# A change to a kernel

A Trainium2 kernel in raw Bass. Each change is traced through the code before it is run; then its result is given, and at the end why.

## The inputs

From the reference program:

~~~python
D_MODEL = 1024
BATCH = 1
SEQ = 128
DEPTH = 1
DEC_BATCH = 1
DEC_SEQ = 512
PAST_LEN = 128
GRID_W = 64
D_SSM = D_MODEL // 2
SSM_CH = 16
N_SSM_GROUPS = D_SSM // SSM_CH
SSM_STATE = 64
D_CONV = D_MODEL // 2
CONV_HEADS = 8
CONV_WIDTH = 3
D_MIX = D_SSM + D_CONV
D_IN = D_SSM + 3 * D_CONV
N_MOD = 6
PEER_HEADS = 8
PEER_NKEYS = 128
PEER_TOPK = 16
PEER_DQ = D_MODEL // 4
N_EXPERTS = PEER_NKEYS ** 2
TOKEN_BLOCK = 128
EPS = 1e-6
kernel_name = "hybrid_s5_shortconv_peer_diffusion_step"
~~~

The reference program's inputs, by name, type and shape:

~~~text
x_prompt: float32 [1, 128, 1024]
x_sample: float32 [1, 512, 1024]
state_ssm_re: float32 [1, 1, 2, 32, 64]
state_ssm_im: float32 [1, 1, 2, 32, 64]
c: float32 [1, 1024]
c_ctx: float32 [1024]
w_mod: float32 [1, 1024, 6144]
b_mod: float32 [1, 6144]
norm1_g: float32 [1, 1024]
norm2_g: float32 [1, 1024]
w_in: float32 [1, 1024, 2048]
lam_re: float32 [1, 2, 32, 64]
lam_im: float32 [1, 2, 32, 64]
log_dt: float32 [1, 2, 32]
b_re: float32 [1, 2, 32, 64, 16]
b_im: float32 [1, 2, 32, 64, 16]
c_re: float32 [1, 2, 32, 16, 64]
c_im: float32 [1, 2, 32, 16, 64]
d_skip: float32 [1, 512]
w_glu: float32 [1, 512, 512]
b_glu: float32 [1, 512]
conv_w: float32 [1, 3, 512]
conv_b: float32 [1, 512]
out_norm_g: float32 [1, 1024]
w_out: float32 [1, 1024, 1024]
w_query: float32 [1, 1024, 2048]
sub_keys: float32 [1, 2, 128, 128]
expert_u: float32 [1, 16384, 1024]
expert_v: float32 [1, 16384, 1024]
final_norm_g: float32 [1024]
~~~

## The kernel

This version passes the check below. Parts that the changes do not touch are left out, as marked.

~~~python
from contextlib import ExitStack
import concourse.bass as bass
from concourse import mybir
F32 = mybir.dt.float32
U32 = mybir.dt.uint32
I32 = mybir.dt.int32
ALU = mybir.AluOpType
ACT = mybir.ActivationFunctionType
AX = mybir.AxisListType
P = 128
D = 1024
KD = D // P
CTX = 128
# ... lines 14 to 18 left out
DC = D // 2
KS = DS // P
GC = 16
# ... lines 22 to 24 left out
Q = 8
NCC = CTX // Q
NCL = LAT // Q
NCH = NCC + NCL
NQ = 2 * NPAIR
NLAG = 2 * Q - 1
SEG = 16
NMOD = 6
NMT = NMOD * KD
MCH = 2
# ... lines 35 to 37 left out
DQ = 256
# ... lines 39 to 48 left out
COL_BMOD = 0
# ... lines 50 to 56 left out
NCOL = COL_OG + KD
# ... lines 58 to 67 left out
def build(nc, xT, condT, cols, w_mod, w_u, w_tiles, w_o, ssm, bc, dskip, skT, w_query, table, y_out, st_out, kfull):
    ctx = ExitStack()
    with ctx:
# ... lines 71 to 74 left out
        bank = [ctx.enter_context(nc.psum_tensor(f"bank{i}", [P, 512], F32)) for i in range(8)]
# ... lines 76 to 79 left out
        r2 = sb("r2", [P, 17408])
        def part(r, a, n):
            return r[:, a:a + n]
        hT = hT_r[:, :].rearrange("p (k t) -> p k t", k=KD)
        wms = [part(r2, 0, 2048), part(r2, 2048, 2048)] + [part(r1, 2048 * i, 2048) for i in range(4)] + [part(r1, 10496, 2048), part(r2, 13056, 2048)]
        wu = part(r2, 4096, 4096).rearrange("p (k m) -> p k m", k=KD)
        BP = [part(r, 0, 4096).rearrange("p (w q s c) -> p w q s c", w=4, q=8, s=Q) for r in (x_r, mix_r)]
        Bb = part(mix_r, 4096, 1024).rearrange("p (r q c) -> p r q c", r=2, q=NQ)
        dsk = part(x_r, 4096, 512)
        BPT = part(r1, 0, 8192).rearrange("p (q r n) -> p q r n", q=NQ, r=2)
        CP = part(r1, 8192, 9216).rearrange("p (r q j c) -> p r q j c", r=2, q=NQ, j=Q + 1)
# ... lines 91 to 97 stand in the diff
        sq = [part(r2, 16000, T), part(r2, 16640, T)]
        uT = part(r2, 12544, 2560).rearrange("p (s m c) -> p s m c", s=Q, m=KS)
        U = part(r2, 4096, NG * NCH).rearrange("p (g c) -> p g c", g=NG)
        Bd = part(r2, 15360, 2048).rearrange("p (r q c) -> p r q c", r=2, q=NQ)
        HH = part(r2, 8192, NCH * 64).rearrange("p (c r d q) -> p c r d q", c=NCH, r=2, d=2)
# ... lines 103 to 109 left out
        Hb = part(r1, 4096, 2048).rearrange("p (c r q) -> p c r q", c=NCL, r=2)
        Hbc = part(r1, 6144, 1024).rearrange("p (c r q) -> p c r q", c=TG, r=2)
        Yc = part(r1, 7168, 1024).rearrange("p (t x) -> p t x", t=Q)
        mixc = part(mix_r, 0, 1024).rearrange("p (k t) -> p k t", k=KD)
# ... lines 114 to 117 left out
        ccx = part(mix_r, 3584, 512).rearrange("p (k t) -> p k t", k=KS)
        cvx = part(mix_r, 4096, 512).rearrange("p (k t) -> p k t", k=KS)
        sqx = [part(mix_r, 4608, 512), part(mix_r, 3584, 512)]
        rcx = part(r2, 7680, 512)
# ... lines 122 to 124 left out
        wt = part(r2, 13312, 2048).rearrange("p (a k m) -> p a k m", a=2, k=KD)
        wtc = [part(x_r, 1024 * (i + 1), 1024).rearrange("p (k m) -> p k m", k=KD) for i in range(4)] + [wt[:, i, :, :] for i in range(2)]
# ... lines 127 to 129 left out
        woB = part(x_r, 1024, 4096).rearrange("p (m k c) -> p m k c", m=4, k=KD)
# ... lines 131 to 135 left out
        wqa = part(mix_r, 1024, 2048).rearrange("p (k m) -> p k m", k=KD)
# ... lines 137 to 153 left out
        ident = sb("ident", [P, P])
        ones = sb("ones", [P, P])
        headones = sb("headones", [P, P])
# ... lines 157 to 162 left out
        colv = sb("colv", [P, NCOL])
        condr = sb("condr", [P, KD, 2])
        cond = sb("cond", [P, KD, TG])
        modT = sb("modT", [P, NMT, 2])
        modrow = sb("modrow", [P, 2, MCH * P])
# ... lines 168 to 172 left out
        AR = sb("AR", [P, 2, NQ])
        AI = sb("AI", [P, 2, NQ])
        fin = sb("fin", [P, 2, NQ])
        sk = sb("sk", [P, 2, NKEY])
        eps_c = sb("eps_c", [P, 1])
        frs = sb("frs", [P, P])
        rsx = rnx = frs[:, :]
        small = sb("small", [P, 4])
# ... lines 181 to 195 left out
        ld_wob = sem("ld_wob")
        ld_xc = sem("ld_xc")
        ld_xl = sem("ld_xl")
        ld_wq0 = sem("ld_wq0")
        ld_wq = sem("ld_wq")
        wtg_in = sem("wtg_in")
# ... lines 202 to 205 left out
        mod_tr = sem("mod_tr")
        mod_free = sem("mod_free")
        mod_ready = sem("mod_ready")
        bp_ready = sem("bp_ready")
        bpt_mm = sem("bpt_mm")
        bpt_ev = sem("bpt_ev")
        cp_ready = sem("cp_ready")
        p9_ready = sem("p9_ready")
        bb_ready = sem("bb_ready")
        bd_ready = sem("bd_ready")
# ... lines 216 to 222 left out
        xs_ready = sem("xs_ready")
        h_ready = sem("h_ready")
        u_mm = sem("u_mm")
# ... lines 226 to 229 left out
        m_mm = sem("m_mm")
# ... lines 231 to 236 left out
        scan_lat = sem("scan_lat")
        hbc_ready = sem("hbc_ready")
        hb_ready = sem("hb_ready")
        zc_mm = sem("zc_mm")
        ccx_ev = sem("ccx_ev")
        chx_ev = sem("chx_ev")
        cvx_ev = sem("cvx_ev")
# ... lines 244 to 250 left out
        sqc_ready = sem("sqc_ready")
        sqc_used = sem("sqc_used")
        rms_c = sem("rms_c")
# ... lines 254 to 274 left out
        dve_seq = sem("dve_seq")
# ... lines 276 to 310 left out
        wtc_in = [sem(f"wtc_in{i}") for i in range(6)]
# ... lines 312 to 314 left out
        NALL = NBLK * HEADS
        NQC = 2 * HEADS
# ... lines 317 to 326 stand in the diff
        @block.sync
        def _(sp):
            w_mod_v = w_mod.rearrange("(k p) m -> p k m", p=P)
            def load_mod(n):
                if n >= 8:
                    sp.wait_ge(mod_mm, n - 7 if n < 10 else n - 1)
                slot = n if n < 8 else n % 2
# ... lines 334 to 341 stand in the diff
            for j in range(4):
                sp.dma_start(hT[:, 2 * j:2 * j + 2, :], xT[:, 2 * j:2 * j + 2, :]).then_inc(ld_x[j], 16)
# ... lines 344 to 347 left out
            sp.dma_start(dsk[0:NCH, :], dskip).then_inc(ld_dsk, 16)
# ... lines 349 to 351 left out
            sp.wait_ge(bpt_mm, 13)
            sp.dma_start(xtc, xT[:, :, 0:CTX]).then_inc(ld_xc, 16)
            sp.wait_ge(d_mm, 1)
            for q in range(4):
                load_conv_ctx(q)
# ... lines 357 to 381 stand in the diff
                if u == 1:
                    sp.wait_ge(yl_mm, 4)
# ... lines 384 to 388 left out
                sp.dma_start(wqb, w_query[:, :, h * DQ:(h + 1) * DQ]).then_inc(ld_wq, 16)
            def load_conv_lat(n):
                sp.wait_ge(zl_mm, 2 * n + 2 if n < 2 else n + 3)
                sp.dma_start(wt[:, n % 2, :, :], w_tiles[n]).then_inc(wtl_in[n % 2], 16)
            def load_out_lat(m):
                sp.wait_ge(zol_mm, m - 3)
                sp.dma_start(woA[:, m - 4, :, :], w_o[:, m, :, :]).then_inc(wol_in[m - 4], 16)
# ... lines 396 to 417 left out
        def _(pe):
            mm = nc.tensor.matmul
            turn = nc.tensor.transpose
            def mod_slab(n):
                stage, k = n // KD, n % KD
                slot = n if n < 8 else n % 2
                pe.wait_ge(wm_in[slot], 16 if n < 8 else ((n - 8) // 2 + 2) * 16)
                if k == 0 and stage:
                    pe.wait_ge(mod_free, 2 * stage)
                for h in range(2):
                    for a in range(4):
                        last = mm(bank[6 + h][TG * a:TG * a + TG, 0:CW], cond[:, k, :], wms[slot][:, (4 * h + a) * CW:(4 * h + a + 1) * CW],
                                  start=(k == 0), stop=(k == KD - 1))
                last.then_inc(mod_mm, 1)
            def mod_turn(stage):
# ... lines 433 to 441 stand in the diff
                mm(bank[4][:, :], ones[:, :], sq[k % 2][:, CTX:T], start=(k == 0), stop=(k == KD - 1))
                mm(bank[5][:, 0:CTX], ones[:, :], sq[k % 2][:, 0:CTX], start=(k == 0), stop=(k == KD - 1)).then_inc(sq_used, 1)
            pe.wait_ge(silu_done, 1)
            for n in range(KD):
# ... lines 446 to 452 stand in the diff
                    pe.wait_ge(bpt_ev, x - 1)
                else:
# ... lines 455 to 463 stand in the diff
                for m in range(KS):
                    last = mm(bank[m][:, :], wu[:, k, m * P:(m + 1) * P], hT[:, k, CTX:T], start=(k == 0), stop=(k == KD - 1))
                    if k == KD - 1:
                        last.then_inc(u_mm, 1)
            def u_select(a):
                for s in range(Q):
                    for j in range(4):
                        if a and s == 0:
                            pe.wait_ge(us_ev, j + 1)
                        row = slice(TG * j, TG * j + TG)
                        col32 = slice(s // 2 * TG, s // 2 * TG + TG)
# ... lines 475 to 505 stand in the diff
            turn_input(13)
# ... lines 507 to 517 stand in the diff
                    pe.wait_ge(s_ev, g - 1)
                for j in range(2):
                    q = 2 * g + j
                    for r in range(2):
                        for a in range(2):
# ... lines 523 to 530 stand in the diff
            for d in range(2):
# ... lines 532 to 542 left out
            for a in range(2):
# ... lines 544 to 552 left out
                last.then_inc(m_mm, 1)
            mod_slab(20)
            mod_slab(21)
            def conv_ctx(r):
# ... lines 557 to 571 stand in the diff
                for term in range(5):
                    r = (term - 1) // 2
                    for a in range(2):
                        for j in range(4):
                            g = 8 * j + 2 * i + a
                            pr = g // 2
# ... lines 578 to 584 left out
                            else:
                                last = mm(out[0:NCC], Hbc[half, 0:NCC, r, pr], CP[half, r, NPAIR + pr, 0:Q, :].rearrange("p j c -> p (j c)"),
# ... lines 587 to 601 stand in the diff
                for k in range(KS):
                    last = mm(bank[5][:, m * P:(m + 1) * P], wt[:, m // 2, (m % 2) * KS + k, :], gTc[:, k, :], start=(k == 0), stop=(k == KS - 1))
            last.then_inc(zgc_mm, 1)
            def y_lat(n, i):
                for term in range(5):
                    r = (term - 1) // 2
                    for a in range(2):
                        for h in range(2):
                            g = 8 * (2 * n + h) + 2 * i + a
                            pr = g // 2
                            half = slice(64 * a, 64 * a + 64)
                            out = bank[YBANK[n][a]][64 * h:64 * h + 64, i * P:(i + 1) * P]
                            if term == 0:
                                last = mm(out, U[:, g, NCC:NCH], M[:, g, :], start=True, stop=False)
                            elif term % 2:
                                last = mm(out, HH[half, NCC:NCH, r, 0, pr], CP[half, r, pr, 1:Q + 1, :].rearrange("p j c -> p (j c)"),
                                          start=False, stop=False)
                            else:
                                last = mm(out, Hb[half, :, r, pr], CP[half, r, NPAIR + pr, 0:Q, :].rearrange("p j c -> p (j c)"),
                                          start=False, stop=(term == 4))
                        if i == 3 and term == 4:
                            last.then_inc(yl_mm, 1)
            def out_ctx(first, ks, ready):
                pe.wait_ge(mixc_ready, ready)
                for m in range(KD):
                    w = (woA if m < 4 else woB)[:, m % 4, :, :]
                    for k in ks:
                        last = mm(bank[3 + m // 4][:, (m % 4) * P:(m % 4 + 1) * P], w[:, k, :], mixc[:, k, :],
# ... lines 630 to 642 stand in the diff
                pe.wait_ge(sqc_ready, 3 + h)
# ... lines 644 to 649 stand in the diff
                    pe.wait_ge(sc_ev, u)
                else:
                    pe.wait_ge(ld_wq0, 16)
# ... lines 653 to 703 left out
            def turn_hidden(b, tg):
                at = HID[b % 2][tg % 2]
# ... lines 706 to 736 left out
            def latent_front(n):
# ... lines 738 to 794 left out
                for m in {37: (0, 1), 38: (2, 3), 40: (4,), 42: (5,), 44: (6,), 46: (7,)}.get(n, ()):
# ... lines 796 to 798 left out
                    mm(bank[6][:, :], ones[:, :], sql[m % 2], start=(m == 0), stop=(m == KD - 1)).then_inc(sql_used, 1)
# ... lines 800 to 810 stand in the diff
            turn_y(0)
# ... lines 812 to 845 left out
        def _(act):
# ... lines 847 to 857 left out
            for k in range(KD):
# ... lines 859 to 861 left out
                A(sq[k % 2], hT[:, k, :], ACT.Square).then_inc(sq_ready, 1)
            act.wait_ge(sq_used, KD)
            A(rs[:, 0:CTX], bank[5][:, 0:CTX], ACT.Sqrt, scale=1.0 / D, bias=eps_c[:, 0:1])
            A(rs[:, CTX:T], bank[4][:, :], ACT.Sqrt, scale=1.0 / D, bias=eps_c[:, 0:1]).then_inc(rms_act, 2)
            def mod_rows(stage):
                for h in range(2):
                    act.wait_ge(mod_mm, KD * (stage + 1))
                    if stage:
                        act.wait_ge(mod_tr, 2 * stage - 1 + h)
                    A(modrow[:, h, :], bank[6 + h][:, 0:CW], ACT.Copy).then_inc(mod_row, 1)
            def modulate(shift, k, c, lo, hi):
# ... lines 873 to 910 stand in the diff
            A(dcol[:, :], bank[3][:, 0:4], ACT.Copy).then_inc(act_seq, 1)
# ... lines 912 to 917 left out
            act.wait_ge(bp_ready, 2)
            for g in range(16):
                d, pr = g // 8, (g % 8) * 2
                act.wait_ge(s_mm, g + 1)
                for r in range(2):
                    src = bank[4 + g % 2][:, 0:4 * NCH].rearrange("p (q r c) -> p c r q", q=2, r=2)[:, :, r, :]
                    if d == 0:
                        last = A(HH[:, 1:NCH, r, 0, pr:pr + 2], src[:, 0:NCH - 1, :], ACT.Copy)
                    else:
                        A(HH[:, NCC:0:-1, r, 1, pr:pr + 2], src[:, 0:NCC, :], ACT.Copy)
                        last = A(HH[:, NCH - 1:NCC:-1, r, 1, pr:pr + 2], src[:, NCC + 1:NCH, :], ACT.Copy)
                last.then_inc(s_ev, 1)
            for n in range(8):
# ... lines 931 to 960 stand in the diff
                  bank[YBANK[n][a]][:, :].rearrange("p (i t c) -> p t i c", i=4, t=Q), ACT.Gelu_apprx_tanh).then_inc(yl_gelu, 1)
            for h in range(2):
                act.wait_ge(x1c_ready, h + 1)
                act.wait_ge(sqc_used, 2 - h)
                A(sqx[h], xtc[:, 4 * h:4 * h + 4, :].rearrange("p k t -> p (k t)"), ACT.Square).then_inc(sqc_ready, 1)
            act.wait_ge(sqc_used, 3)
            A(rnx, bank[1][:, 0:P], ACT.Sqrt, scale=1.0 / D, bias=eps_c[:, 0:1]).then_inc(rms_c, 1)
            act.wait_ge(mod_ready, 2)
            act.wait_ge(xsc_ready, 1)
            for k in range(KD):
                modulate(3, k, 0, 0, CTX).then_inc(h_ready, 1)
            def take_q(u):
                act.wait_ge(q_mm, u + 1)
                A(qT.rearrange("p h t -> p (h t)"), bank[2][:, 0:DQ], ACT.Copy).then_inc(q_ev, 1)
            def take_scores(u):
# ... lines 976 to 978 left out
                A(sc.rearrange("p h t -> p (h t)"), bank[2][:, DQ:2 * DQ], ACT.Copy).then_inc(sc_ev, 1)
            def take_q_lat(u, h):
                act.wait_ge(lq_mm, 2 * (u - HEADS) + h + 1)
                A(qTl[:, h, :], bank[2 + h][:, :], ACT.Copy).then_inc(lq_ev, 1)
            def take_scores_lat(u):
# ... lines 984 to 987 left out
                A(sc.rearrange("p h t -> p (h t)"), bank[2][:, 0:DQ], ACT.Copy).then_inc(sc_ev, 1)
            def exps(t):
                act.wait_ge(cand_ready, t + 1)
                A(e16, top, ACT.Exp, bias=small[:, 0:1], accum_out=small[:, 1:2]).then_inc(exp_done, 1)
# ... lines 992 to 994 left out
            def take_hidden(b, tg):
# ... lines 996 to 998 left out
                at = HID[b % 2][tg % 2]
# ... lines 1000 to 1022 left out
            def latent_front(n):
                if 1 <= n < 5:
                    m = n - 1
                    act.wait_ge(zl_mm, m + 1)
                    A(mixl[:, m, :], bank[4 + m % 2][:, :], ACT.Sigmoid, bias=col(COL_BGLU + m)).then_inc(sgl_ev, 1)
# ... lines 1028 to 1030 left out
                if n == 8:
                    act.wait_ge(sql_used, 4)
                    A(rsl, bank[6][:, :], ACT.Sqrt, scale=1.0 / DS, bias=eps_c[:, 0:1]).then_inc(rms_l, 1)
                for i in range(KS):
                    c = 4 + 6 * i
                    if n == c + 2:
                        act.wait_ge(zl_mm, KS + 3 * i + 1)
                        act.wait_ge(cbl_ev if i else glul_ev, i if i else KS)
                        A(ccl, bank[4][:, :], ACT.Copy).then_inc(ccl_ev, 1)
# ... lines 1040 to 1042 left out
                    if n == c + 9:
                        act.wait_ge(sql_used, KS + 1 + i)
                        act.wait_ge(mixl_ready, 1 + i)
                        A(rsl, bank[6][:, :], ACT.Sqrt, scale=1.0 / (DC // 8), bias=eps_c[:, 0:1]).then_inc(rms_l, 1)
# ... lines 1047 to 1049 left out
                if n == 47:
                    act.wait_ge(sql_used, 2 * KD)
                    A(rsl, bank[6][:, :], ACT.Sqrt, scale=1.0 / D, bias=eps_c[:, 0:1]).then_inc(rms_l, 1)
                if 50 <= n < 53:
                    act.wait_ge(xsl_ready, n - 49)
                    for k in range(3 * (n - 50), min(3 * (n - 50) + 3, KD)):
# ... lines 1056 to 1063 stand in the diff
                    gelu_lat(n, a)
            take_hidden(0, 0)
# ... lines 1066 to 1107 left out
        def _(dve):
            V = nc.vector
            link = Chain(dve, dve_seq)
            tt, ts, stt = V.tensor_tensor, V.tensor_scalar, V.scalar_tensor_tensor
# ... lines 1112 to 1126 left out
            ts(sv[:, 4, :], sv[:, 4, :], PI_IN, -PI_IN, ALU.min, ALU.max).then_inc(ssm_dve, 1)
# ... lines 1128 to 1142 left out
                n *= 2
            link(*[V.tensor_copy(P9r[:, j, :, :], P9[:, Q - j, :, :]) for j in range(Q + 1)])
# ... lines 1145 to 1151 stand in the diff
            link(V.reciprocal(sv[:, 2, :], sv[:, 1, :]))
            im = P9[:, 1, 1, :]
# ... lines 1154 to 1162 left out
            V.tensor_copy(sv[:, 9, :], sv[:, 4, :]).then_inc(bb_ready, 1)
            dve.wait_ge(rms_act, 2)
            link(V.reciprocal(rs, rs))
            for k in range(KD):
                tt(hT[:, k, :], hT[:, k, :], rs, ALU.mult).then_inc(xs_ready, 1)
            def chunk_inputs(n):
                d, h = n // 2, n % 2
                if n >= 2:
# ... lines 1171 to 1199 stand in the diff
            ct = tv.rearrange("p (q j c) -> p q j c", q=4, j=Q + 1)
            for q4 in range(CP_POOL, NQ, 4):
                q = slice(q4, q4 + 4)
                J = Q + 1
                w = P9 if q4 < NPAIR else P9r
                pw = [w[:, :, r, q].rearrange("p s (q a) -> p q s a", a=1).broadcast_to([P, 4, J, GC]) for r in range(2)]
                cv = [bcs[:, 2 + r, q, :].rearrange("p q (a c) -> p q a c", a=1).broadcast_to([P, 4, J, GC]) for r in range(2)]
                o = [CP[:, r, q, :, :] for r in range(2)]
                link(tt(o[0], pw[0], cv[0], ALU.mult), tt(ct, pw[1], cv[1], ALU.mult))
# ... lines 1209 to 1218 stand in the diff
                x, o = slice(n - 1, n), slice(n, 2 * n)
                xr, xi = (v[:, x, :].broadcast_to([P, n, NQ]) for v in (PR, PI))
# ... lines 1221 to 1225 left out
            def lag_blocks():
                zero = (Q - 1) * GC
                dst = Ksb[:, :, zero:zero + GC]
# ... lines 1229 to 1233 left out
                tt(dst, dst, dm[:, :, :], ALU.add).then_inc(k_ev, 1)
            NJ = NCH // SEG
            step_a = part(mix_r, 0, 64).rearrange("p (j r x) -> p j r x", j=1, r=2)
            step_b = part(mix_r, 64, 64).rearrange("p (j r x) -> p j r x", j=1, r=2)
            many_a = part(r2, 15360, 256).rearrange("p (j r x) -> p j r x", j=NJ - 1, r=2)
            many_b = part(r2, 15616, 256).rearrange("p (j r x) -> p j r x", j=NJ - 1, r=2)
            seg = HHs.rearrange("p (j i) r x -> p j i r x", i=SEG)
            def advance(prev, cur, ta, tb, re, im):
                link(tt(ta, prev, re, ALU.mult),
                     tt(tb[:, :, 0, :], prev[:, :, 1, :], im[:, :, 0, :], ALU.mult),
                     tt(tb[:, :, 1, :], prev[:, :, 0, :], im[:, :, 1, :], ALU.mult))
                link(tt(ta, ta, cur, ALU.add))
                return tt(cur, ta, tb, ALU.add)
            def spread(v, n):
                return v[:, :, :].rearrange("p (a r) x -> p a r x", a=1).broadcast_to([P, n, 2, NQ])
# ... lines 1249 to 1266 stand in the diff
            ccx1 = ccx.rearrange("p k t -> p (k t)")
            tt(ccx1, ccx1, bank[1][:, :], ALU.mult).then_inc(chx_ev, 1)
# ... lines 1269 to 1272 left out
            dve.wait_ge(zc_mm, 12)
            tt(mixc[:, KS:KD, :].rearrange("p k t -> p (k t)"), cvx.rearrange("p k t -> p (k t)"), bank[2][:, :], ALU.mult).then_inc(cvx_ev, 1)
            def enter_segment(j):
                s0 = j * SEG
                cur = HHs[:, s0:s0 + SEG, :, :]
                last = HHs[:, s0 - 1:s0, :, :].broadcast_to([P, SEG, 2, NQ])
                link(tt(seg_a, last, PR.rearrange("p i (a x) -> p i a x", a=1).broadcast_to([P, SEG, 2, NQ]), ALU.mult),
                     tt(seg_b[:, :, 0, :], last[:, :, 1, :], PI, ALU.mult), tt(seg_b[:, :, 1, :], last[:, :, 0, :], PI, ALU.mult))
# ... lines 1281 to 1288 stand in the diff
            dve.wait_ge(cvx_ev, 1)
            for m in range(KS):
                last = stt(mixc[:, KS + m, :], mixc[:, KS + m, :], col(COL_OG + KS + m), rcx[:, m * P:(m + 1) * P], ALU.mult, ALU.mult)
# ... lines 1292 to 1305 stand in the diff
                for j in range(4):
# ... lines 1307 to 1320 stand in the diff
                    dve.wait_ge(sc_ev, t + 1)
                    dve.nop(nofuse=True)
                b, h8 = t // HEADS, t % HEADS
                src = sc if t < NQC else scst[:, h8, b - 2, :].rearrange("p (h n) -> p h n", h=2)
# ... lines 1325 to 1476 left out
        def _(pool):
            G_ = nc.gpsimd
# ... lines 1479 to 1487 left out
            G_.iota(iota[:, :], [[1, TOPK]], base=0, channel_multiplier=0, allow_small_or_imprecise_dtypes=True).then_inc(consts, 1)
            link(G_.memset(esel, 0.0), G_.tensor_tensor(diag16[:, :], fold[:, 0:GC], fold[:, GC:TG], ALU.add))
            for a in range(2):
# ... lines 1491 to 1496 stand in the diff
                q = slice(q4, q4 + 4)
                w = P9 if q4 < NPAIR else P9r
                J = Q + 1
                pw = [w[:, :, r, q].rearrange("p s (q a) -> p q s a", a=1).broadcast_to([P, 4, J, GC]) for r in range(2)]
# ... lines 1501 to 1504 left out
                link(T_(o[0], o[0], tp, ALU.subtract))
                link(T_(o[1], pw[0], cv[1], ALU.mult), T_(tp, pw[1], cv[0], ALU.mult))
# ... lines 1507 to 1518 stand in the diff
                pool.wait_ge(topk_done, G + 1)
# ... lines 1520 to 1544 left out
    out["w_tiles"] = np.concatenate([conv, glu.reshape(KS // 2, P, KD, P)], axis=0)
    out["w_o"] = tiles(a["w_out"][0]).transpose(1, 0, 2, 3)
# ... lines 1547 to 1575 left out
~~~

## The check

Each version is built for the chip and then run in the instruction-level simulator with its race detector on. The run must end, and the outputs must be finite and agree with the reference within bounds. A version can fail by a data race, a semaphore race, a deadlock, NaN or inf, wrong values, a read of memory that it has not written, or a refusal by the build. The simulator fills memory that was never written with NaN and refuses most reads of bytes that still belong to an earlier tile.

## Change 1, to the kernel above

~~~diff
--- before.py
+++ after.py
@@ -91,7 +91,6 @@
         bcs = part(r2, 8192, 2048).rearrange("p (v q c) -> p v q c", v=4, q=NQ)
         P9 = part(r2, 10240, 576).rearrange("p (j r q) -> p j r q", j=Q + 1, r=2)
         P9r = part(r2, 10816, 576).rearrange("p (j r q) -> p j r q", j=Q + 1, r=2)
-        P9n = part(r2, 15104, 256).rearrange("p (j q) -> p j q", j=Q)
         tp = part(r2, 11392, 576).rearrange("p (q j c) -> p q j c", q=4, j=Q + 1)
         tv = part(r2, 11968, 576)
         rs = part(r2, 15360, T)
@@ -317,10 +316,11 @@
         NCONV = 3 * KS
         ACC = [(0, 1), (6, 7)]
         HID = [((4, 5), (0, 1)), ((4, 5), (6, 7))]
+        WTC = [0, 1, 2, 3, 4, 5, 0, 1, 2, 3, 0, 1]
         YBANK = [(6, 7), (0, 5)]
         MBANK = [(0, 1, 4, 5), (2, 3, 4, 5)]
         HID_AT = {3: (0,), 4: (1,), 5: (2,), 6: (3,), 7: ()}
-        CP_POOL = 8
+        CP_POOL = 4
         CW = MCH * P
         OUT_BANK = [4, 5, 7]
         block = ctx.enter_context(nc.Block())
@@ -334,8 +334,8 @@
                 sp.dma_start(wms[slot], w_mod_v[:, n % KD, n // KD * 2048:(n // KD + 1) * 2048]).then_inc(wm_in[slot], 16)
             def load_conv_ctx(q):
                 if q >= 6:
-                    sp.wait_ge(zc_mm, q - 5)
-                sp.dma_start(wtc[q % 6], w_tiles[3 * (q % 4) + q // 4]).then_inc(wtc_in[q % 6], 16)
+                    sp.wait_ge(zc_mm, (1, 2, 3, 4, 7, 8)[q - 6])
+                sp.dma_start(wtc[WTC[q]], w_tiles[3 * (q % 4) + q // 4]).then_inc(wtc_in[WTC[q]], 16)
             sp.dma_start(condr[:, :, :], condT).then_inc(ld_cond, 16)
             sp.dma_start(colv[:, :], cols).then_inc(ld_cond, 16)
             sp.dma_start(ssmv[:, :, :], ssm).then_inc(ld_ssm, 16)
@@ -357,25 +357,25 @@
             sp.wait_ge(us_mm, 2)
             for q in range(4, 6):
                 load_conv_ctx(q)
-            for n in range(18, 22):
+            for n in range(18, 24):
                 load_mod(n)
             for q in range(6, 10):
                 load_conv_ctx(q)
-            for n in range(22, 24):
-                load_mod(n)
+            sp.wait_ge(m_mm, 2)
+            sp.dma_start(wqa, w_query[:, :, 0:DQ]).then_inc(ld_wq0, 16)
+            sp.wait_ge(zc_mm, 6)
+            for j in range(2):
+                sp.dma_start(wt[:, j, :, :], w_tiles[NCONV + j]).then_inc(wtg_in, 16)
             for q in range(10, 12):
                 load_conv_ctx(q)
             sp.wait_ge(zc_mm, 10)
-            sp.dma_start(woB, w_o[:, 4:8, :, :]).then_inc(ld_wob, 16)
+            sp.dma_start(woB[:, 2:4, :, :], w_o[:, 6:8, :, :]).then_inc(ld_wob, 16)
             sp.wait_ge(zc_mm, 12)
-            for j in range(2):
-                sp.dma_start(wt[:, j, :, :], w_tiles[NCONV + j]).then_inc(wtg_in, 16)
+            sp.dma_start(woB[:, 0:2, :, :], w_o[:, 4:6, :, :]).then_inc(ld_wob, 16)
             sp.wait_ge(mod_mm, 24)
             sp.dma_start(woA, w_o[:, 0:4, :, :]).then_inc(ld_woa, 16)
             sp.wait_ge(scan_ctx, 1)
             sp.dma_start(st_out, fin[:, :, :]).then_inc(st_dma, 16)
-            sp.wait_ge(m_mm, 2)
-            sp.dma_start(wqa, w_query[:, :, 0:DQ]).then_inc(ld_wq0, 16)
             sp.wait_ge(zoc_mm, 2)
             sp.dma_start(xtl, xT[:, :, CTX:T]).then_inc(ld_xl, 16)
             def load_query(u):
@@ -433,9 +433,12 @@
                 for h in range(2):
                     pe.wait_ge(mod_row, 2 * stage + h + 1)
                     sel = ident[:, :].rearrange("p (a c) -> p a c", c=TG)[:, :, 0:2]
+                    at = COL_BMOD + 16 * stage + 8 * h
+                    out = bank[6 + h][:, CW:CW + 16]
                     for m in range(MCH):
-                        last = mm(bank[6 + h][:, CW + m * 8:CW + m * 8 + 8], modrow[:, h, m * P:(m + 1) * P], sel, start=True, stop=True)
-                    last.then_inc(mod_tr, 1)
+                        mm(out[:, m * 8:m * 8 + 8], modrow[:, h, m * P:(m + 1) * P], sel, start=(m == 0), stop=False, skip_group_check=True)
+                    bias = colv[:, at:at + 8].rearrange("p (a m c) -> p m a c", m=MCH, c=1).broadcast_to([P, MCH, 4, 2])
+                    mm(out, ident[:, :], bias, start=False, stop=True, skip_group_check=True).then_inc(mod_tr, 1)
             pe.wait_ge(consts, 1)
             for k in range(KD):
                 pe.wait_ge(sq_ready, k + 1)
@@ -446,7 +449,7 @@
                 mod_slab(n)
             mod_turn(0)
             def turn_input(e):
-                x = e if e < 10 else e + 1
+                x = e if e < 8 else e + 1
                 if e % 4 == 0:
                     pe.wait_ge(bp_ready, e // 4 + 1)
                 if x >= 2:
@@ -455,9 +458,8 @@
                     pe.wait_ge(rms_act, 2)
                 q0 = 2 * (e % 4)
                 for j in range(4):
-                    for w in range(2):
-                        src = BP[e // 4 % 2][:, 2 * (j % 2) + w, q0 + j // 2, :, :].rearrange("p s c -> p (s c)")
-                        last = mm(bank[4 + x % 2][:, j * P:(j + 1) * P], src, ident[:, :], start=(w == 0), stop=(w == 1))
+                    src = BP[e // 4 % 2][:, j % 2, q0 + j // 2, :, :].rearrange("p s c -> p (s c)")
+                    last = turn(bank[4 + x % 2][:, j * P:(j + 1) * P], src, ident[:, :])
                 last.then_inc(bpt_mm, 1)
             def u_lat(k):
                 pe.wait_ge(h_ready, k + 1)
@@ -475,31 +477,24 @@
                         last = mm(bank[j][col32, 0:KS * NCH], esel[row, a, s % 2, :], uT[row, s, :, :].rearrange("p m c -> p (m c)"),
                                   start=(s % 2 == 0), stop=(s % 2 == 1))
                 last.then_inc(us_mm, 1)
-            for e in range(4):
-                turn_input(e)
             pe.wait_ge(ld_wu, 16)
             for k in range(KD):
                 u_lat(k)
                 mod_slab(KD + k)
-                if k == 1:
-                    turn_input(4)
-                    turn_input(5)
-                if k == 3:
-                    turn_input(6)
-                    turn_input(7)
-                if k == 5:
-                    turn_input(8)
-                    turn_input(9)
-            pe.wait_ge(bpt_ev, 9)
+                if k in (1, 4):
+                    for e in range(4):
+                        turn_input((0 if k == 1 else 4) + e)
+            pe.wait_ge(bpt_ev, 7)
             for m in range(KS):
                 for k in range(KD):
                     last = mm(bank[4][:, m * P:(m + 1) * P], wu[:, k, m * P:(m + 1) * P], hT[:, k, 0:CTX], start=(k == 0), stop=(k == KD - 1))
             last.then_inc(bpt_mm, 1)
-            turn_input(10)
-            turn_input(11)
+            mod_turn(1)
+            for e in range(8, 12):
+                turn_input(e)
             pe.wait_ge(ld_dsk, 16)
             pe.wait_ge(u_ev, KS)
-            pe.wait_ge(bpt_ev, 11)
+            pe.wait_ge(bpt_ev, 9)
             pe.wait_ge(esel_ready, 1)
             u_select(0)
             turn_input(12)
@@ -507,11 +502,11 @@
             u_select(1)
             turn_input(14)
             turn_input(15)
-            mod_turn(1)
             pe.wait_ge(us_ev, 8)
             for gq in range(4):
                 last = mm(bank[3][:, gq:gq + 1], dsk[0:NCH, gq * P:(gq + 1) * P], ident[0:NCH, 0:1], start=True, stop=True)
             last.then_inc(d_mm, 1)
+            mod_slab(16)
             pe.wait_ge(bpt_ev, 17)
             for g in range(16):
                 if g >= 2:
@@ -523,8 +518,8 @@
                             last = mm(bank[4 + g % 2][64 * a:64 * a + 64, (2 * j + r) * NCH:(2 * j + r + 1) * NCH],
                                       BPT[:, q, r, 64 * a:64 * a + 64], U[:, 2 * (q % NPAIR) + a, :], start=True, stop=True)
                 last.then_inc(s_mm, 1)
-            mod_slab(16)
-            mod_slab(17)
+                if g == 7:
+                    mod_slab(17)
             pe.wait_ge(bd_ready, 1)
             pe.wait_ge(cp_ready, 2)
             pe.wait_ge(dm_ready, 1)
@@ -557,15 +552,10 @@
                 pe.wait_ge(m_ev, (1, 2, 5)[r])
                 for i in range(4):
                     q = 4 * r + i
-                    pe.wait_ge(wtc_in[q % 6], (q // 6 + 1) * 16)
+                    pe.wait_ge(wtc_in[WTC[q]], WTC[:q + 1].count(WTC[q]) * 16)
                     for k in range(KD):
-                        last = mm(bank[r][:, i * P:(i + 1) * P], wtc[q % 6][:, k, :], hT[:, k, 0:CTX], start=(k == 0), stop=(k == KD - 1))
+                        last = mm(bank[r][:, i * P:(i + 1) * P], wtc[WTC[q]][:, k, :], hT[:, k, 0:CTX], start=(k == 0), stop=(k == KD - 1))
                     last.then_inc(zc_mm, 1)
-            conv_ctx(0)
-            mod_slab(22)
-            mod_slab(23)
-            conv_ctx(1)
-            conv_ctx(2)
             pe.wait_ge(m_ev, 8)
             pe.wait_ge(hbc_ready, 1)
             for i in range(4):
@@ -587,15 +577,17 @@
                                           start=False, stop=(term == 4))
                         if i == 3 and term == 4:
                             last.then_inc(yc_mm, 1)
-            mod_turn(2)
-            pe.wait_ge(ccx_ev, 1)
-            pe.wait_ge(sqc_ready, 1)
-            mm(bank[0][:, :], headones[:, :], sqx[1], start=True, stop=True).then_inc(sqc_used, 1)
+            conv_ctx(0)
             pe.wait_ge(yc_gelu, 2)
             for t in range(Q):
                 last = turn(bank[3 + t // 4][:, (t % 4) * P:(t % 4 + 1) * P], Yc[:, t, :], ident[:, :])
                 if t % 4 == 3:
                     last.then_inc(gtc_mm, 1)
+            mod_slab(22)
+            mod_slab(23)
+            conv_ctx(1)
+            mod_turn(2)
+            conv_ctx(2)
             pe.wait_ge(wtg_in, 32)
             pe.wait_ge(gtc_ev, 2)
             for m in range(KS):
@@ -630,13 +622,16 @@
                                   start=first and m % 4 == 0 and k == ks[0], stop=not first and k == ks[-1], skip_group_check=True)
                     if not first and m % 4 == 3:
                         last.then_inc(zoc_mm, 1)
+            pe.wait_ge(ccx_ev, 1)
+            pe.wait_ge(sqc_ready, 1)
+            mm(bank[0][:, :], headones[:, :], sqx[1], start=True, stop=True).then_inc(sqc_used, 1)
             pe.wait_ge(chx_ev, 1)
             pe.wait_ge(sqc_ready, 2)
             for m in range(KS):
                 last = mm(bank[1][:, 0:P], ones[:, :], sqx[0][:, m * P:(m + 1) * P], start=(m == 0), stop=(m == KS - 1))
             last.then_inc(sqc_used, 1)
             pe.wait_ge(ld_woa, 16)
-            pe.wait_ge(ld_wob, 16)
+            pe.wait_ge(ld_wob, 32)
             out_ctx(True, range(KS, KD), 1)
             out_ctx(False, range(KS), 2)
             for h in range(2):
@@ -644,6 +639,10 @@
                 for m in range(KS):
                     last = mm(bank[1][:, 0:P], ones[:, :], sqx[h][:, m * P:(m + 1) * P], start=(h == 0 and m == 0), stop=(h == 1 and m == KS - 1))
             last.then_inc(sqc_used, 1)
+            pe.wait_ge(hb_ready, 1)
+            pe.wait_ge(mod_free, 6)
+            for i in range(3):
+                y_lat(0, i)
             def query(u):
                 if u:
                     pe.wait_ge(ld_wq, 16 * u)
@@ -800,11 +799,9 @@
             pe.wait_ge(ld_sk, 16)
             query(0)
             scores(0)
-            pe.wait_ge(hb_ready, 1)
-            pe.wait_ge(mod_free, 6)
-            for n in range(2):
-                for i in range(4):
-                    y_lat(n, i)
+            y_lat(0, 3)
+            for i in range(4):
+                y_lat(1, i)
             spread_experts(0)
             turn_hidden(0, 0)
             turn_hidden(0, 1)
@@ -873,38 +870,41 @@
                 return A(hT[:, k, lo:hi], hT[:, k, lo:hi], ACT.Identity, scale=gs[:, k, c:c + 1],
                          bias=modT[:, shift * KD + k, c:c + 1])
             def take_input(e):
-                act.wait_ge(bpt_mm, (e if e < 10 else e + 1) + 1)
-                x = e if e < 10 else e + 1
+                act.wait_ge(bpt_mm, (e if e < 8 else e + 1) + 1)
+                x = e if e < 8 else e + 1
                 A(BPT[:, 2 * e:2 * e + 2, :, :].rearrange("p q r n -> p (q r n)"), bank[4 + x % 2][:, :], ACT.Copy).then_inc(bpt_ev, 1)
             def take_select(a):
                 act.wait_ge(us_mm, a + 1)
                 for j in range(4):
                     A(U[:, 2 * j + a::8, :], bank[j][:, 0:KS * NCH].rearrange("p (m c) -> p m c", m=KS), ACT.Copy).then_inc(us_ev, 1)
+            def mod_take(stage):
+                for h in range(2):
+                    at = 16 * stage + 8 * h
+                    act.wait_ge(mod_tr, 2 * stage + h + 1)
+                    A(modT[:, at:at + 8, :].rearrange("p (a m) c -> p a m c", m=MCH),
+                      bank[6 + h][:, CW:CW + 16].rearrange("p (m a c) -> p a m c", m=MCH, a=4), ACT.Copy).then_inc(mod_free, 1)
             mod_rows(0)
+            mod_take(0)
             act.wait_ge(mod_ready, 1)
             for k in range(KD):
                 act.wait_ge(xs_ready, k + 1)
                 modulate(0, k, 0, 0, CTX)
                 modulate(0, k, 1, CTX, T).then_inc(h_ready, 1)
-                if k < 4:
-                    take_input(k)
-                if k == 5:
-                    take_input(4)
-                    take_input(5)
-            for e in range(6, 10):
+            for e in range(8):
                 take_input(e)
             for m in range(KS):
                 act.wait_ge(u_mm, m + 1)
                 A(uT[:, :, m, NCC:NCH], bank[m][:, :].rearrange("p (c s) -> p s c", s=Q), ACT.Copy).then_inc(u_ev, 1)
-            act.wait_ge(bpt_mm, 11)
+            mod_rows(1)
+            act.wait_ge(bpt_mm, 9)
             A(uT[:, :, :, 0:NCC], bank[4][:, :].rearrange("p (m c s) -> p s m c", m=KS, s=Q), ACT.Copy).then_inc(bpt_ev, 1)
-            take_input(10)
-            take_input(11)
+            mod_take(1)
+            for e in range(8, 12):
+                take_input(e)
             take_select(0)
             take_input(12)
             take_input(13)
             take_select(1)
-            mod_rows(1)
             take_input(14)
             take_input(15)
             act.wait_ge(d_mm, 1)
@@ -931,30 +931,33 @@
                 a, j = n // 4, n % 4
                 act.wait_ge(m_mm, a + 1)
                 A(M[:, 2 * j + a::8, :], bank[MBANK[a][j]][:, :].rearrange("p (q x) -> p q x", q=4), ACT.Copy).then_inc(m_ev, 1)
-            act.wait_ge(zc_mm, 4)
-            A(ccx.rearrange("p k t -> p (k t)"), bank[0][:, :], ACT.Copy).then_inc(ccx_ev, 1)
-            mod_rows(2)
             act.wait_ge(scan_ctx, 1)
             A(Hbc[:, 0:NCC, :, :], HH[:, NCC - 1::-1, :, 1, :], ACT.Copy).then_inc(hbc_ready, 1)
-            act.wait_ge(cvx_ev, 1)
-            A(sqx[1], mixc[:, KS:KD, :].rearrange("p k t -> p (k t)"), ACT.Square).then_inc(sqc_ready, 1)
             for a in range(2):
                 act.wait_ge(yc_mm, a + 1)
                 A(Yc.rearrange("p t (i a c) -> p t i a c", i=4, a=2)[:, :, :, a, :],
                   bank[4 + a][:, :].rearrange("p (i t c) -> p t i c", i=4, t=Q), ACT.Gelu_apprx_tanh).then_inc(yc_gelu, 1)
+            act.wait_ge(zc_mm, 4)
+            A(ccx.rearrange("p k t -> p (k t)"), bank[0][:, :], ACT.Copy).then_inc(ccx_ev, 1)
             for h in range(2):
                 act.wait_ge(gtc_mm, h + 1)
                 A(gTc.rearrange("p j (c t) -> p t j c", t=Q)[:, 4 * h:4 * h + 4, :, :],
                   bank[3 + h][:, :].rearrange("p (t j c) -> p t j c", t=4, j=4)[:, :, :, 0:NCC], ACT.Copy).then_inc(gtc_ev, 1)
-            act.wait_ge(sqc_used, 1)
-            A(rcx, bank[0][:, :], ACT.Sqrt, scale=1.0 / (DC // 8), bias=eps_c[:, 0:1]).then_inc(rms_c, 1)
+            mod_rows(2)
+            mod_take(2)
             act.wait_ge(zgc_mm, 1)
             for m in range(KS):
                 A(mixc[:, m, :], bank[5][:, m * P:(m + 1) * P], ACT.Sigmoid, bias=col(COL_BGLU + m)).then_inc(sgc_ev, 1)
+            act.wait_ge(cvx_ev, 1)
+            A(sqx[1], mixc[:, KS:KD, :].rearrange("p k t -> p (k t)"), ACT.Square).then_inc(sqc_ready, 1)
+            act.wait_ge(sqc_used, 1)
+            A(rcx, bank[0][:, :], ACT.Sqrt, scale=1.0 / (DC // 8), bias=eps_c[:, 0:1]).then_inc(rms_c, 1)
             act.wait_ge(gluc_ev, 1)
             A(sqx[0], mixc[:, 0:KS, :].rearrange("p k t -> p (k t)"), ACT.Square).then_inc(sqc_ready, 1)
             act.wait_ge(sqc_used, 2)
             A(rsx, bank[1][:, 0:P], ACT.Sqrt, scale=1.0 / DS, bias=eps_c[:, 0:1]).then_inc(rms_c, 1)
+            act.wait_ge(scan_lat, 1)
+            A(Hb, HH[:, NCH - 1:NCC - 1:-1, :, 1, :], ACT.Copy).then_inc(hb_ready, 1)
             def gelu_lat(n, a):
                 act.wait_ge(yl_mm, 2 * n + a + 1)
                 A(Yl.rearrange("p t (n i a c) -> p t n i a c", n=2, i=4, a=2)[:, :, n, :, a, :],
@@ -1056,8 +1059,6 @@
                         modulate(3, k, 1, CTX, T).then_inc(h_ready, 1)
             take_q(0)
             take_scores(0)
-            act.wait_ge(scan_lat, 1)
-            A(Hb, HH[:, NCH - 1:NCC - 1:-1, :, 1, :], ACT.Copy).then_inc(hb_ready, 1)
             exps(0)
             for n in range(2):
                 for a in range(2):
@@ -1145,7 +1146,6 @@
             link(V.tensor_copy(AR[:, 0, :], P9[:, Q, 0, :]), V.tensor_copy(AR[:, 1, :], P9[:, Q, 0, :]),
                  V.tensor_copy(AI[:, 1, :], P9[:, Q, 1, :]), ts(AI[:, 0, :], P9[:, Q, 1, :], -1.0, None, ALU.mult))
             V.tensor_copy(sv[:, 11, :], sv[:, 3, :]).then_inc(p9_ready, 1)
-            link(ts(P9n, P9[:, 0:Q, 1, :], -1.0, None, ALU.mult))
             link(ts(sv[:, 0, :], P9[:, 1, 0, :], -1.0, None, ALU.add))
             link(tt(sv[:, 1, :], lre, lre, ALU.mult), tt(sv[:, 2, :], lim, lim, ALU.mult))
             link(tt(sv[:, 1, :], sv[:, 1, :], sv[:, 2, :], ALU.add))
@@ -1171,29 +1171,19 @@
                     dve.wait_ge(bpt_mm, 4 * (n - 1))
                 w = P9r[:, 1:Q + 1] if d == 0 else P9[:, 0:Q]
                 q = slice(d * NPAIR + 8 * h, d * NPAIR + 8 * h + 8)
-                pr, pi = (w[:, :, r, q].rearrange("p s (q a) -> p q s a", a=1).broadcast_to([P, 8, Q, GC]) for r in range(2))
-                ni = (P9n[:, ::-1, :] if d == 0 else P9n)[:, :, q].rearrange("p s (q a) -> p q s a", a=1).broadcast_to([P, 8, Q, GC])
-                br, bi = (Bb[:, r, q, :].rearrange("p q (a c) -> p q a c", a=1).broadcast_to([P, 8, Q, GC]) for r in range(2))
+                pw = [w[:, :, r, q].rearrange("p s (q a) -> p q s a", a=1).broadcast_to([P, 8, Q, GC]) for r in range(2)]
+                bb = [Bb[:, r, q, :].rearrange("p q (a c) -> p q a c", a=1).broadcast_to([P, 8, Q, GC]) for r in range(2)]
                 o = [BP[n % 2][:, w4, :, :, :] for w4 in range(4)]
-                tt(o[0], pr, br, ALU.mult)
-                tt(o[1], ni, bi, ALU.mult)
-                tt(o[2], pr, bi, ALU.mult)
-                tt(o[3], pi, br, ALU.mult).then_inc(bp_ready, 1)
-            def mod_take(stage):
-                for h in range(2):
-                    at = 16 * stage + 8 * h
-                    dve.wait_ge(mod_tr, 2 * stage + h + 1)
-                    src = bank[6 + h][:, CW:CW + 16].rearrange("p (m a c) -> p a m c", m=MCH, a=4)
-                    dst = modT[:, at:at + 8, :].rearrange("p (a m) c -> p a m c", m=MCH)
-                    bias = colv[:, COL_BMOD + at:COL_BMOD + at + 8].rearrange("p (a m c) -> p a m c", m=MCH, c=1).broadcast_to([P, 4, MCH, 2])
-                    tt(dst, src, bias, ALU.add).then_inc(mod_free, 1)
+                link(tt(o[0], pw[0], bb[0], ALU.mult), tt(o[2], pw[1], bb[1], ALU.mult),
+                     tt(o[1], pw[0], bb[1], ALU.mult), tt(o[3], pw[1], bb[0], ALU.mult))
+                tt(o[0], o[0], o[2], ALU.subtract)
+                tt(o[1], o[1], o[3], ALU.add).then_inc(bp_ready, 1)
             def gains(sc_at, g_at, takes):
                 dve.wait_ge(mod_free, takes)
                 g = colv[:, g_at:g_at + KD].rearrange("p (k a) -> p k a", a=1).broadcast_to([P, KD, 2])
                 stt(gs[:, :, :], modT[:, sc_at * KD:(sc_at + 1) * KD, :], 1.0, g, ALU.add, ALU.mult).then_inc(mod_ready, 1)
             dve.wait_ge(bb_ready, 1)
             chunk_inputs(0)
-            mod_take(0)
             gains(1, COL_N1, 2)
             for n in range(1, 4):
                 chunk_inputs(n)
@@ -1209,10 +1199,8 @@
                 link(tt(o[0], o[0], ct, ALU.subtract))
                 link(tt(o[1], pw[0], cv[1], ALU.mult), tt(ct, pw[1], cv[0], ALU.mult))
                 link(stt(o[1], o[1], -1.0, ct, ALU.mult, ALU.subtract))
-                if q4 == CP_POOL + 12:
-                    mod_take(1)
             V.tensor_copy(sv[:, 10, :], sv[:, 4, :]).then_inc(cp_ready, 1)
-            dve.wait_ge(u_mm, KS)
+            dve.wait_ge(bpt_mm, 9)
             link(V.tensor_copy(PR[:, 0, :], AR[:, 0, :]), V.tensor_copy(PI[:, 0, :], AI[:, 1, :]))
             n = 1
             while n < SEG:
@@ -1249,18 +1237,15 @@
             dve.wait_ge(s_ev, 16)
             link(V.tensor_copy(fin[:, :, :], HHs[:, NCC, :, :]))
             link(V.tensor_copy(HHs[:, NCC, :, :], ssmv[:, 3:5, :]), V.memset(HHs[:, 0, :, :], 0.0))
-            one = slice(0, 1)
             for i in range(1, NCC):
                 link(advance(HHs[:, i - 1:i, :, :], HHs[:, i:i + 1, :, :], step_a, step_b, spread(AR, 1), spread(AI, 1)))
                 if i == 4:
                     lag_blocks()
             advance(HHs[:, NCC - 1:NCC, :, :], fin[:, :, :].rearrange("p (a r) x -> p a r x", a=1), step_a, step_b,
                     spread(AR, 1), spread(AI, 1)).then_inc(scan_ctx, 1)
-            def latent_steps(lo, hi):
-                rest = slice(1, NJ)
-                for i in range(lo, hi):
-                    link(advance(seg[:, rest, i - 1, :, :], seg[:, rest, i, :, :], many_a, many_b,
-                                 spread(AR, NJ - 1), spread(AI, NJ - 1)))
+            rest = slice(1, NJ)
+            for i in range(1, SEG):
+                link(advance(seg[:, rest, i - 1, :, :], seg[:, rest, i, :, :], many_a, many_b, spread(AR, NJ - 1), spread(AI, NJ - 1)))
             cw = [[col(COL_CW + tap * KS + i) for i in range(KS)] for tap in range(3)]
             dve.wait_ge(ccx_ev, 1)
             dve.wait_ge(zc_mm, 8)
@@ -1281,8 +1266,7 @@
                 link(tt(seg_a, seg_a, cur, ALU.add))
                 link(tt(cur[:, :, 0, :], seg_a[:, :, 0, :], seg_b[:, :, 0, :], ALU.subtract),
                      tt(cur[:, :, 1, :], seg_a[:, :, 1, :], seg_b[:, :, 1, :], ALU.add))
-            latent_steps(1, 9)
-            mod_take(2)
+            enter_segment(2)
             gains(4, COL_N2, 6)
             dve.wait_ge(rms_c, 1)
             link(V.reciprocal(rcx, rcx))
@@ -1292,14 +1276,15 @@
             last.then_inc(mixc_ready, 1)
             dve.wait_ge(sgc_ev, KS)
             tt(mixc[:, 0:KS, :], mixc[:, 0:KS, :], gTc, ALU.mult).then_inc(gluc_ev, 1)
-            latent_steps(9, 11)
+            enter_segment(3)
             dve.wait_ge(rms_c, 2)
             link(V.reciprocal(rsx, rsx))
             dve.wait_ge(gluc_ev, 1)
             for m in range(KS):
                 last = stt(mixc[:, m, :], mixc[:, m, :], col(COL_OG + m), rsx, ALU.mult, ALU.mult)
             last.then_inc(mixc_ready, 1)
-            latent_steps(11, SEG)
+            enter_segment(4)
+            V.tensor_copy(small[:, 2:3], eps_c[:, :]).then_inc(scan_lat, 1)
             dve.wait_ge(ld_xc, 16)
             for h in range(2):
                 dve.wait_ge(zoc_mm, h + 1)
@@ -1307,14 +1292,10 @@
                     m = 4 * h + j
                     last = stt(xtc[:, m, :], bank[3 + h][:, j * P:(j + 1) * P], modT[:, 2 * KD + m, 0:1], xtc[:, m, :], ALU.mult, ALU.add)
                 last.then_inc(x1c_ready, 1)
-            enter_segment(2)
             dve.wait_ge(rms_c, 3)
             link(V.reciprocal(rnx, rnx))
             dve.wait_ge(x1c_ready, 2)
             tt(hT[:, :, 0:CTX], xtc, rnx.rearrange("p (a t) -> p a t", a=1).broadcast_to([P, KD, CTX]), ALU.mult).then_inc(xsc_ready, 1)
-            enter_segment(3)
-            enter_segment(4)
-            V.tensor_copy(small[:, 2:3], eps_c[:, :]).then_inc(scan_lat, 1)
             NT = 25
             def best_keys(cl, t):
                 if t < NQC:
@@ -1491,6 +1472,12 @@
                 for b in range(2):
                     last = G_.tensor_copy(esel[:, a, b, b * GC:(b + 1) * GC], fold[:, a * GC:(a + 1) * GC])
             last.then_inc(esel_ready, 1)
+            pool.wait_ge(bb_ready, 1)
+            pool.wait_ge(xs_ready, KD)
+            link(G_.memset(Bd, 0.0))
+            link(G_.tensor_copy(Bd[0:64, :, :, 0:GC], Bb[0:64, :, :, :]))
+            link(G_.tensor_copy(Bd[64:128, :, :, GC:2 * GC], Bb[64:128, :, :, :]))
+            pool.sem_inc(bd_ready, 1)
             pool.wait_ge(p9_ready, 1)
             pool.wait_ge(ld_bc, 16)
             for q4 in range(0, CP_POOL, 4):
@@ -1507,12 +1494,6 @@
                 link(T_(o[1], o[1], tp, ALU.add))
                 link(G_.tensor_scalar(o[1], o[1], -1.0, None, ALU.mult))
             pool.sem_inc(cp_ready, 1)
-            pool.wait_ge(bb_ready, 1)
-            pool.wait_ge(xs_ready, KD)
-            link(G_.memset(Bd, 0.0))
-            link(G_.tensor_copy(Bd[0:64, :, :, 0:GC], Bb[0:64, :, :, :]))
-            link(G_.tensor_copy(Bd[64:128, :, :, GC:2 * GC], Bb[64:128, :, :, :]))
-            pool.sem_inc(bd_ready, 1)
             pool.sem_inc(v_done, SLOTS)
             for G in range(NALL):
                 e = G % 2
~~~

### Trace

1. Hunks in order.
 - The `P9n` view (r2 15104..15360) goes.
 - `WTC` is added and `CP_POOL` becomes 4.
 - `load_conv_ctx` takes slots from `WTC` and waits on zc_mm (1,2,3,4,7,8).
 - SP loads slabs 18..23 together, moves `wqa` and `wt` earlier, and splits `woB` into two DMAs.
 - `mod_turn` adds the bias by a matmul (banks 6, 7, columns 256..272).
 - `turn_input` becomes a plain transpose with the skip at e=8, and its placement around `u_lat` changes.
 - `mod_turn(1)` and slabs 16, 17 move up. Context y runs before `conv_ctx(0)`. The square sums move. Part of `y_lat(0)` moves before the queries.
 - ACT takes `mod_take`, and `Hb` moves up.
 - DVE `chunk_inputs` is rewritten, the bpt_mm wait is raised, and the latent steps and `enter_segment` move up.
 - Pool builds `Bd` before `CP`.

2. P9n readers. The only printed reader was `ni` in `chunk_inputs`, which is gone. New form: `o[0]=pr*br`, `o[2]=pi*bi`, `o[1]=pr*bi`, `o[3]=pi*br` inside one `link`, then `o[0]-=o[2]` and `o[1]+=o[3]`, the last incrementing bp_ready. `turn_input` reads w = `j % 2`, so 0 is real and 1 imaginary. The old sums w0+w1 and w2+w3 give the same two parts. The `link` separates the products from the in-place ops.

3. Turn numbering. For e=0..7, x=e; the context matmul is x=8 (bank 4); e=8 is x=9 (bank 5); e=15 is x=16. PE waits `bpt_ev, 7` before the context group, so x=6, the last user of bank 4, is out. e=9 (x=10, bank 4) waits bpt_ev 9, the context copy. ACT takes 0..7, u, context, 8..11 in the same numbering. `chunk_inputs(3)` waits bpt_mm 8, now exactly e0..7. SP's bpt_mm 13 still means e0..11 plus context. These counts close.

4. Could PE block ACT in the u loop? At k=1, e=2 waits bpt_ev 1, and ACT takes inputs only after all eight modulates. Those need xs_ready, mod_take(0) and mod_ready 1. `mod_turn(0)` precedes `u_lat`, and DVE runs `gains(1)` after chunk 0. At k=4, e=4 wants bp_ready 2, from chunk 1 after that gain, with no return wait. No cycle.

5. Bias matmul. m=0 has start=True and clears the has_written bits of the whole bank; per the Trainium skill's PSUM page, a later matmul without it overwrites clear columns and adds where set. So columns 8..16 are overwritten by m=1, and the identity matmul adds to all 16. Does the clear harm an open slab group? Turn 1 follows slab 15 and slab 16 waits mod_free 4; turn 2 follows slab 23. No group is open. Order: out is (m,a,c); the bias view is `p m a c` of `(a m c)`, giving colv[at+2a+m], as the old add had. `colv`'s load reaches PE through silu_done only if ACT waited for both ld_cond DMAs; that ACT line is left out. The two DMAs share that semaphore, so only 32 shows that condr is complete. The moving operand is SBUF fp32 with three free dims, and a 3-D `sel` against a 2-D out already stood there.

6. mod_take on ACT reads PSUM and writes modT in fp32, which is legal. Stage 1: ACT runs mod_rows(1) (mod_mm 16), the context copy (bpt_mm 9), then mod_take(1) on mod_tr 4; PE emits the context group before `mod_turn(1)`. Stage 2: mod_rows(2) follows the gTc copies, while PE does slabs 22, 23, conv 1, then the turn. `gains` waits mod_free, and `modulate` waits mod_ready. Ordered.

7. Conv slots. q=6..9 use slots 0..3 after zc 1..4; q=10 uses slot 0 after zc 7 (q=6 read), q=11 slot 1 after zc 8. PE waits for q=10: the count of 0 in WTC[:11] is 3, so 48. Slots 4, 5 (wt) serve only q=4, 5, so reloading at zc_mm 6 is safe. woB[2:4] is x_r 3072..5120, slots 2, 3, last read by q=8, 9: zc 10. woB[0:2] waits zc 12. PE waits ld_wob 32, the sum of both DMAs.

8. SP order. load_mod(23) waits mod_mm 22, that is slabs 0..21, all issued by PE before the y and conv work. The zc 1..4 waits follow, needing q=0..3 loaded already. m_mm 2 is earlier on PE. zc 6 needs q=4, 5 loaded; zc 7 needs q=6. mod_mm 24 comes from slabs 22, 23, before conv 1. No cycle.

9. PSUM on PE. Context y uses banks 4, 5 after m_ev 8; conv 0 uses bank 0; the Yc turns use 3, 4 after yc_gelu 2; conv 1, 2 use banks 1, 2; zgc uses bank 5 after both gelus. `out_ctx` follows gtc_ev. The headones sum into bank 0 waits ccx_ev, and bank 1 waits chx_ev. y_lat(0) in 6, 7 waits mod_free 6 from ACT's reads. y_lat(0,3) clears bits later, but columns 0..2 have finished their sums, so data stays.

10. Pool's early Bd (r2 15360..17408) overlays rs and sq. xs_ready 8 is after the last rs read, and sq was consumed before rms_act. bb_ready gives Bb. The wms slots in r2 end at 4096 and at 15104. CP_POOL=4 hands DVE q 4..7, in r1 below slot 6's 10496 for r=0 and above 12800 for r=1. Disjoint.

11. Latent steps now precede the ccx_ev wait, writing many_a, many_b (15360..15872) over Bd. Can PE still be reading Bd? `lag_blocks` at i == 4 combines the zero-lag blocks after the `for d in range(2)` matmuls. Its wait lines are left out, but `dst` needs those results. No printed line contradicts this order.

12. enter_segment moved before woA, woB and gTc are finished with. `seg_a` and `seg_b` are placed in left-out lines, so an overlap with those buffers cannot be shown. HHs rows 16..79 are disjoint from the context rows that Hbc reads. wqa (mix_r 1024..3072) keeps its m_mm 2 wait and clears mixc and ccx; the old load was likewise not ordered against the convolution temporaries.

13. The `dve.wait_ge(bpt_mm, 9)` follows u_mm 4 in PE issue order, and the Trainium skill's TensorE page has matmuls completing in program order, so it is stronger.

14. Hb chain. ACT waits scan_lat after rms_c 2; DVE reaches scan_lat after rms_c 2 and gluc_ev, with nothing further from ACT. PE reaches hb_ready after sqc_ready 4, which ACT gives later than Hb. x1c needs zoc_mm 2, issued before. No cycle. The gains(4) wait on mod_free 6 precedes rms_c 1 on ACT.

15. Weighing. Slot counts, bank handovers and the cross-engine order all close. The riskiest access is many_a over Bd, closed by the lag_blocks dependence; the placement of seg_a stays unseen. A pass is forecast, with a data race as the remaining risk.

Verdict before the run: it passes the check (chance of passing: 80 in 100).

### Result

The version passed the check. It also gave the right result on a Trainium2 chip.

## Why change 1 passed

A near version failed with a data race:

~~~text
RaceCondition: Single-core race (core 0)
WRITE(r2) without proper synchronization with prior op READ(r2) which is PE instruction #220, but this WRITE is only synchronized with PE instructions through #206.
Prior Instruction I-484 :  PE Matmult out=[dt.float32@bank4_set:[[512, 128], [1, 128]]] in=[dt.float32@hT_r_set+3200:[[5120, 128], [1, 128]], dt.float32@r2_set+6656:[[17408, 128], [1, 128]]] start_tensor_calc=False stop_tensor_calc=False tile_size=(128, 128) tile_position=(0, 0) 
Current Instruction I-6829 : DVE TensorCopy wait:S[u_mm]>=4 out=[dt.float32@r2_set+6656:[[17408, 128], [1, 32]]] in=[dt.float32@AR_set:[[64, 128], [1, 32]]]  update:S[dve_seq]++1
~~~

From that version to this one:

~~~diff
--- before.py
+++ after.py
@@ -1201,5 +1201,5 @@
                 link(stt(o[1], o[1], -1.0, ct, ALU.mult, ALU.subtract))
             V.tensor_copy(sv[:, 10, :], sv[:, 4, :]).then_inc(cp_ready, 1)
-            dve.wait_ge(u_mm, KS)
+            dve.wait_ge(bpt_mm, 9)
             link(V.tensor_copy(PR[:, 0, :], AR[:, 0, :]), V.tensor_copy(PI[:, 0, :], AI[:, 1, :]))
             n = 1
~~~

The weakest place is the DVE write of `PR[:, 0, :]`, at r2 6656. `wu` starts at r2 4096 with 512 columns per k, so this is `wu` at k=5. PE still reads `wu` for the context columns after the latent ones.

`u_mm` reaches 4 on the last matmul of `u_lat(7)`. The 8 matmuls of `mod_slab(15)` follow, then the context group. The near version's message fits: the wait covers PE through #206, and 8 + 6 more give #220, the context matmul of m=0, k=5 (hT offset 3200 = 5*640, output bank4).

Before the change, `mod_take(1)` stood on DVE inside the CP loop. Its wait on `mod_tr` came from `mod_turn(1)`, which PE issued after the context group. Moving `mod_take` to ACT removed that cover and left `dve.wait_ge(u_mm, KS)` too early.

The passing version has `dve.wait_ge(bpt_mm, 9)`. Turns 0 to 7 give 8 increments and the context group's last matmul gives the ninth. Since matmuls complete in program order, as the Trainium skill's TensorE page states, every read of `wu` is then over. The rule comes from the code's order and the message.

The trace in hindsight. The forecast was right. One clause of step 1 is wrong: no `bpt_mm` wait is raised on DVE; a wait on `u_mm` is replaced by one on `bpt_mm`, as step 13 treats it. Step 3's recount (eight turns, then the context group as the ninth `bpt_mm`) with step 13 decides the case, and both hold. Step 13 only says the wait is "stronger"; it names neither `PR` over `wu` nor the removed `mod_take(1)` that had covered it, so the main risk was closed without being seen. Step 15 instead called `many_a` over Bd the riskiest.

Steps 5 (`silu_done`), 11 (waits in `lag_blocks`) and 12 (`seg_a` placement) rested on left-out lines. The pass shows no fault at those places in the simulator, and the chip run gave the right result.

To carry over. When a block with a wait is moved to another engine, list the later writes on the old engine that relied on that wait. For each one that reuses a buffer, find the last reader and, where that is a matmul as here, check that the remaining wait covers it, for example by counting an increment by it or by a later matmul.
